# A change to a kernel

A Trainium2 kernel in raw Bass. Each change is traced through the code before it is run; then its result is given, and at the end why.

## The inputs

From the reference program:

~~~python
D_MODEL = 1024
BATCH = 1
SEQ = 256
DEPTH = 2
DEC_BATCH = 8
DEC_SEQ = 1
PAST_LEN = 1024
PAGE_SIZE = 128
HEAD_DIM = 64
DSWA_GROUPS = ((128, 1), (512, 4), (2048, 16))
HEADS_PER_GROUP = 2
A_HEADS = HEADS_PER_GROUP * len(DSWA_GROUPS)
A_WIDTH = A_HEADS * HEAD_DIM
A_OUT = HEADS_PER_GROUP * HEAD_DIM
CONV_WIDTH = 384
CONV_K = 3
C_HEADS = 4
C_DK = 64
C_DV = 64
C_WIDTH = C_HEADS * C_DK
CHUNK = 64
N_BRANCH = 3
D_FF = 4 * D_MODEL
ROPE_THETA = 10000.0
EPS = 1e-6
NEG_BIG = -1e30
LB_FLOOR = 1e-30
IN_COLS = 3 * A_WIDTH + 3 * CONV_WIDTH + 4 * C_WIDTH + N_BRANCH * D_MODEL
kernel_name = 'hybrid_dilated_conv_hgrn2_step'
_drawn_inputs = setup_inputs
def setup_inputs(seed: int = 0) -> dict:
    key = jax.random.key(seed)
    ks = jax.random.split(key, 24)
    d = D_MODEL
    def nrm(k, shape, scale=1.0):
        return jax.random.normal(k, shape, jnp.float32) * scale
    def kv_shape(win):
        return (DEPTH, DEC_BATCH, win, 2, HEADS_PER_GROUP, HEAD_DIM)
    return {
        'x_prompt': nrm(ks[0], (BATCH, SEQ, d)),
        'x_sample': nrm(ks[1], (DEC_BATCH, DEC_SEQ, d)),
        'cache_kv_w128': nrm(ks[2], kv_shape(DSWA_GROUPS[0][0])),
        'cache_kv_w512': nrm(ks[3], kv_shape(DSWA_GROUPS[1][0])),
        'cache_kv_w2048': nrm(ks[4], kv_shape(DSWA_GROUPS[2][0])),
        'state_conv': nrm(ks[5], (DEPTH, DEC_BATCH, CONV_K - 1, CONV_WIDTH)),
        'state_hgrn': nrm(ks[6], (DEPTH, DEC_BATCH, C_HEADS, C_DK, C_DV), 0.3),
        'w_in': nrm(ks[7], (DEPTH, d, IN_COLS), d ** -0.5),
        'b_gate': nrm(ks[8], (DEPTH, N_BRANCH * d), 0.1),
        'norm1': 1.0 + nrm(ks[9], (DEPTH, d), 0.05),
        'conv_w': nrm(ks[10], (DEPTH, CONV_K, CONV_WIDTH), CONV_K ** -0.5),
        'hgrn_lb': nrm(ks[11], (DEPTH, C_WIDTH), 0.5),
        'hgrn_norm': 1.0 + nrm(ks[12], (DEPTH, C_WIDTH), 0.05),
        'w_pa': nrm(ks[13], (DEPTH, A_OUT, d), A_OUT ** -0.5),
        'w_pb': nrm(ks[14], (DEPTH, CONV_WIDTH, d), CONV_WIDTH ** -0.5),
        'w_pc': nrm(ks[15], (DEPTH, C_WIDTH, d), C_WIDTH ** -0.5),
        'w_o': nrm(ks[16], (DEPTH, d, d), d ** -0.5),
        'norm2': 1.0 + nrm(ks[17], (DEPTH, d), 0.05),
        'w_up': nrm(ks[18], (DEPTH, d, D_FF), d ** -0.5),
        'w_down': nrm(ks[19], (DEPTH, D_FF, d), D_FF ** -0.5),
        'norm_f': 1.0 + nrm(ks[20], (d,), 0.05),
    }
def setup_inputs(seed=0):
    import zlib
    import numpy as np
    out = dict(_drawn_inputs(seed))
    spreads = {}
    factors = {'hgrn_norm': 2.861}
    for name, (base, spread) in spreads.items():
        noise = np.random.default_rng([zlib.crc32(name.encode()), seed]).standard_normal(out[name].shape)
        drawn = base * np.exp(spread * noise) if base else spread * noise
        out[name] = __import__('jax').numpy.asarray(drawn.astype(out[name].dtype))
    for name, factor in factors.items():
        out[name] = (out[name] * factor).astype(out[name].dtype)
    return out
~~~

## The kernel

This version passes the check below. Parts that the changes do not touch are left out, as marked.

~~~python
from contextlib import ExitStack
import numpy as np
import concourse.bass as bass
from concourse import mybir
F32 = mybir.dt.float32
F32R = mybir.dt.float32r
U32 = mybir.dt.uint32
ALU = mybir.AluOpType
ACT = mybir.ActivationFunctionType
AX_X = mybir.AxisListType.X
P = 128
D_MODEL, DEPTH, PROMPT, SAMPLES, PAST = 1024, 2, 256, 8, 1024
TOK = PROMPT + SAMPLES
KT = D_MODEL // P
HD = 64
HALF = P // 2
GROUPS = ((128, 1), (512, 4), (2048, 16))
NG = len(GROUPS)
BAND = 128
D_FF = 4 * D_MODEL
FT = D_FF // P
EPS = 1e-6
LB_FLOOR = 1e-30
NEG = -1e30
SCALE = HD ** -0.5
ROW = 2 * 2 * HD
CT_Q, CT_K, CT_V, CT_HB, CT_GB, CT_GC, CT_CQ, CT_CF, CT_CI, CT_CO, CT_GATE = 0, 3, 6, 9, 12, 15, 18, 20, 22, 24, 26
N_GATE = 24
PAIR_ORDER = [10, 9, 11, 12, 0, 1, 2, 3, 4, 5, 6, 7, 8] + list(range(13, 25))
CT_OF_OUT = [2 * c + h for c in PAIR_ORDER for h in range(2)]
OUT_OF_CT = {ct: o for o, ct in enumerate(CT_OF_OUT)}
BRANCHES, BRANCH_GATE = ((1, 3), (4, 2), (0, 1)), (1, 2, 0)
BT = 6
U_IN, U_O, U_UP, U_DN, UNITS = 0, 58, 66, 98, 130
ALONE = 42
UNIT_KINDS = [("in", o) for o in range(ALONE)]
for _i in range(KT // 2):
    UNIT_KINDS += [("in", ALONE + 2 * _i), ("in", ALONE + 2 * _i + 1), ("br", 2 * _i), ("br", 2 * _i + 1)]
UNIT_OF = {kind: u for u, kind in enumerate(UNIT_KINDS)}
O_IN, O_O, O_UP, O_DN, OUTS = 0, 50, 58, 90, 98
RING = 4
PAIRS = UNITS // 2
LEVELS = [1, 2, 4, 8, 16, 32, 64, 128]
TURNS = (
    ["norm1"]
    + ["values T", "sample values T"]
    + [f"level {i} {h}" for i in range(9) for h in range(2)]
    + ["recurrence", "decayed keys T", "state"]
    + ["sample q T", "sample kv T 0", "sample kv T 1"]
    + ["scores 0 0", "scores 1 0", "scores 0 1", "scores 1 1", "scores 0 2", "scores 1 2"]
# ... lines 51 to 57 left out
TURN = {name: i for i, name in enumerate(TURNS)}
BANK_TURNS = [len(TURNS[b::4]) for b in range(4)]
OTHER_SIGNAL = {f"branch {m} 2" for m in range(KT)}
READY_TURNS = [sum(name not in OTHER_SIGNAL for name in TURNS[b::4]) for b in range(4)]
READY_INDEX = {name: sum(t not in OTHER_SIGNAL for t in TURNS[i % 4:i + 1:4]) for name, i in TURN.items()}
DVE_STEPS, ACT_STEPS, POOL_STEPS = 23, 1, 68
ZW = 256
C_G1, C_G2, C_BG, C_CW, C_HN, C_LB, C_OM, NPAR = 0, 8, 16, 40, 49, 51, 53, 55
K_ONE, K_ID, K_BLK, K_COS, K_SIN, K_DIAG, K_HSEL = 0, 128, 256, 384, 648, 912, 936
NCONST = 936 + 128
def slot(l, u):
    return (l * UNITS + u) % RING
def bank_of(l, o):
    return (l * OUTS + o) % 4
def trunk(nc, io):
    with ExitStack() as ctx:
        def sb(name, shape, dt=F32, stack=ctx):
            return stack.enter_context(nc.sbuf_tensor(name, shape, dt))
        def sem(name):
            return ctx.enter_context(nc.semaphore(name))
# ... lines 78 to 85 left out
        levels = sb("levels", [P, P + 7 * HALF])
# ... lines 87 to 97 left out
        with ExitStack() as early:
# ... lines 99 to 103 left out
            kg = sb("kg", [P, 2, TOK], stack=early)
            v_tm = sb("v_tm", [P, 2, 2, P], stack=early)
# ... lines 106 to 123 left out
            v_cache = sb("v_cache", [P, SAMPLES, NG, P], stack=early)
            with ExitStack() as s:
                cum_f = sb("cum_f", [P, 2, PROMPT], stack=s)
                suf_f = sb("suf_f", [P, 2, PROMPT], stack=s)
                q_lv = sb("q_lv", [P, 2, 2, PROMPT], stack=s)
                k_lv = sb("k_lv", [P, 2, 2, PROMPT], stack=s)
                att = sb("att", [P, 2, 4, P], stack=s)
                att_far = sb("att_far", [P, 2, 2, P], stack=s)
                k_tm = sb("k_tm", [P, 2, 2, P], stack=s)
                state_s = sb("state_s", [P, SAMPLES, 2, HD], stack=s)
# ... lines 134 to 153 left out
        swapped_qk = gates[:, 4:10, :]
        q_rows = gates[:, 12:24, :].rearrange("p a t -> p (a t)")[:, 0:SAMPLES * NG * P].rearrange(
            "p (b g c) -> p b g c", b=SAMPLES, g=NG)
        ident = consts[:, K_ID:K_ID + P]
        ones = consts[:, K_ONE:K_ONE + P]
        blk = consts[:, K_BLK:K_BLK + P]
        cos = consts[:, K_COS:K_COS + TOK]
# ... lines 161 to 163 left out
        main = [ctx.enter_context(nc.psum_tensor(f"main{i}", [P, 512], F32)) for i in range(4)]
        small = [ctx.enter_context(nc.psum_tensor(f"small{i}", [P, 512], F32)) for i in range(4)]
# ... lines 166 to 188 left out
        sigmoids = sem("sigmoids")
        decays = sem("decays")
        kg_ready = sem("kg_ready")
        att_clear = sem("att_clear")
        v_tm_ready = sem("v_tm_ready")
        v_out, v_rows_in = sem("v_out"), sem("v_rows_in")
        v_s_ready = sem("v_s_ready")
        level_ready = sem("level_ready")
        level_used = sem("level_used")
        masked = sem("masked")
        far_ready = sem("far_ready")
# ... lines 200 to 203 left out
        final_keys = sem("final_keys")
# ... lines 205 to 247 left out
        waits_over = sem("waits_over")
        def use_bank(pe, l, name):
            i = TURN[name]
            pe.wait_ge(bank_taken[i % 4], l * BANK_TURNS[i % 4] + i // 4 + 1)
            return small[i % 4]
        def done(ins, name):
            ins.then_inc(bank_ready[TURN[name] % 4], 1)
        def take(eng, l, name):
            b = TURN[name] % 4
            eng.wait_ge(bank_ready[b], l * READY_TURNS[b] + READY_INDEX[name])
            return small[b]
        def taken(ins, name):
            ins.then_inc(bank_taken[TURN[name] % 4], 1)
        def after_taken(eng, l, name):
            i = TURN[name]
            eng.wait_ge(bank_taken[i % 4], l * BANK_TURNS[i % 4] + i // 4 + 2)
        def wait_ends(eng):
            eng.sem_inc(waits_over, 1)
        def unit_done(eng, l, u):
            eng.wait_ge(w_used, l * UNITS + 4 + u + 1)
        def z_ready(eng, l, ct):
            eng.wait_ge(out_taken, l * OUTS + 4 + OUT_OF_CT[ct] + 1)
        def x_ready(eng, l, n, m=KT - 1):
            eng.wait_ge(out_taken, l * OUTS + 4 + (0, O_O + m + 1, O_DN + m + 1)[n])
        def stepper(eng, semaphore, l, total):
            count = [0]
            def step(ins):
                count[0] += 1
                ins.then_inc(semaphore, 1)
                eng.wait_ge(semaphore, l * total + count[0])
            def check(fewer=0):
                assert count[0] == total - fewer, (semaphore, count[0])
            return step, check
        def raw_slot(p):
            return (p + 2) % 3 if p < U_UP // 2 else (p - U_UP // 2) % 2
        PIECES = [(0, slice(2 * i, 2 * i + 2)) for i in range(4)] + [(1, slice(4 * i, 4 * i + 4)) for i in range(2)]
        PIECE_DONE = {3: 2, 5: 4}
        def piece_source(i):
            p, ks = PIECES[i]
            first = PAIR_ORDER[p] * 2 * P
            return io["w_in"][bass.ds(0, 1), :, first:first + 2 * P].rearrange("a (k p) n -> p (a k) n", p=P)[:, ks, :]
        def piece_raw(i):
            p, ks = PIECES[i]
            return raw[:, raw_slot(p), ks, :]
        def piece_of(w, i):
            p, ks = PIECES[i]
            return w[:, 2 * p:2 * p + 2, ks, :].rearrange("p u k n -> p k u n")
        def square_of(k):
            return gates[:, 10 + k, :]
        def raw_landings(l, p):
            slots = [raw_slot(q) for q in range(PAIRS)]
            return l * slots.count(raw_slot(p)) + slots[:p + 1].count(raw_slot(p)) - (raw_slot(p) in (raw_slot(0), raw_slot(1)))
        def raw_of(u, k=KT):
            return raw[:, raw_slot(u // 2), 0:k, (u % 2) * P:(u % 2) * P + P]
        STORES, STATE_STORES = 10, 6
        WARM = 12
        SHIFTS = 56
# ... lines 305 to 310 left out
            def weights(p, src, first, k=KT):
                if first is not None:
                    sp.wait_ge(w_lo_ready, first)
                    wait_ends(sp)
                sp.dma_start(raw[:, raw_slot(p), 0:k, :], src).then_inc(raw_landed[raw_slot(p)], 16)
            def columns(w, l, first):
                return io[w][bass.ds(l, 1), :, bass.ds(first, 2 * P)].rearrange("a (k p) n -> p (a k) n", p=P)
            def piece(i):
                sp.dma_start(piece_raw(i), piece_source(i)).then_inc(piece_landed[i], 16)
            def pair(l, p):
                first = l * UNITS + 2 * p
                kind, n = UNIT_KINDS[2 * p] if p < U_O // 2 else ("o", 2 * p - U_O)
                if kind == "in":
                    weights(p, columns("w_in", l, PAIR_ORDER[n // 2] * 2 * P), first)
                elif kind == "br":
                    weights(p, columns("w_br", l, n * P), first, k=BT)
                else:
                    weights(p, columns("w_o", l, n * P), first)
            def store(dst, src, signal=stored):
                sp.dma_start(dst, src).then_inc(signal, 16)
            def shift(l, g, b, first, rows):
                win = GROUPS[g][0]
                n = 16 if rows % 16 == 0 else rows
                src = io[f"cache{g}"][bass.ds(l, 1), bass.ds(b, 1), first + 1:first + 1 + rows]
                dst = io[f"kvs{g}"][bass.ds(l, 1), bass.ds(b, 1), first:first + rows]
                assert first + rows <= win - 1
                sp.dma_start(dst.rearrange("l b (n r) c -> (l b n) (r c)", n=n),
                             src.rearrange("l b (n r) c -> (l b n) (r c)", n=n)).then_inc(shifted, 16)
# ... lines 339 to 480 left out
        def _(pe):
            def first_products():
                pe.wait_ge(setup_done, 1)
                for _ in range(WARM):
                    pe.matmul(small[3][:, 0:P], zeros[:, 0:P], zeros[:, 0:P], start=True, stop=True)
            def first_units():
                for i, (p, ks) in enumerate(PIECES):
# ... lines 488 to 497 left out
                    for u in us:
# ... lines 499 to 501 left out
                        if k == KT - 1:
                            mm.then_inc(w_used, 1)
            def unit_lo_last(u, out):
                pe.wait_ge(w_hi_ready, u + 1)
                for k in range(KT):
                    pe.matmul(out[:, 0:TOK], w_hi[:, u % RING, k, :], h_hi[:, k, :], start=k == 0, stop=False)
                    pe.matmul(out[:, 0:TOK], w_hi[:, u % RING, k, :], h_lo[:, k, :], start=False, stop=False)
                pe.wait_ge(w_lo_ready, u + 5)
                for k in range(KT):
                    last = pe.matmul(out[:, 0:TOK], w_lo[:, u % RING, k, :], h_hi[:, k, :], start=False,
                                     stop=k == KT - 1)
                return last
            def unit(slot, out, rhs_hi, rhs_lo, k0, nk, wk0=0, start=True, stop=True, per_k=None):
                for k in range(nk):
                    if per_k is not None:
                        per_k(k)
                    wh, wl = w_hi[:, slot, wk0 + k, :], w_lo[:, slot, wk0 + k, :]
                    rh, rl = rhs_hi[:, k0 + k, :], rhs_lo[:, k0 + k, :]
                    pe.matmul(out[:, 0:TOK], wh, rh, start=start and k == 0, stop=False)
                    pe.matmul(out[:, 0:TOK], wh, rl, start=False, stop=False)
                    last = pe.matmul(out[:, 0:TOK], wl, rh, start=False, stop=stop and k == nk - 1)
                return last
            def sum_squares(l, name, n):
                pe.wait_ge(sq_ready, l * 2 + n + 1)
                bank = use_bank(pe, l, name)
                done(pe.matmul(bank[:, 0:TOK], ones, sq_sum[:, :], start=True, stop=True), name)
            def transposes(l, name, parts):
                bank = use_bank(pe, l, name)
                for col, src in parts:
                    k, n = src.shape[0], src.size() // src.shape[0]
                    mm = pe.transpose(bank[0:n, col:col + k], src, ident[0:k, 0:k])
                done(mm, name)
            def level(l, i):
                if i:
                    pe.wait_ge(level_ready, l * 8 + i)
                else:
                    pe.wait_ge(kg_ready, l + 1)
                    z_ready(pe, l, CT_CQ + 1)
                def operands(hp, h):
                    rows = slice(h * HD, (h + 1) * HD)
                    if i:
                        return k_lv[rows, i % 2, hp, :], q_lv[rows, i % 2, hp, :]
                    return kg[rows, hp, 0:PROMPT], z[rows, CT_CQ + hp, 0:PROMPT]
                def queries(qq, tb):
                    if not i:
                        return qq[:, tb * P:tb * P + P]
                    return qq[:, tb * P:tb * P + P].rearrange("p (n s t) -> p n s t", s=2, t=LEVELS[i - 1])[:, :, 1, :]
                w = HALF if i else P
                early = P - LEVELS[i - 1] if 0 < i < 8 else P
                banks = [use_bank(pe, l, f"level {i} {h}") for h in range(2)]
                for hp in range(2):
                    for tb in range(2 if i < 8 else 1):
                        for h in range(2):
                            kk, qq = operands(hp, h)
                            if i == 8:
                                out, kk, qq = banks[h][:, hp * P:hp * P + P], kk[:, 0:P], qq[:, P:2 * P]
                            else:
                                c = (hp * 2 + tb) * w
                                out, kk, qq = banks[h][0:early, c:c + w], kk[:, tb * P:tb * P + early], queries(qq, tb)
                            mm = pe.matmul(out, kk, qq, start=True, stop=True)
                            if hp == 1 and (i == 8 or tb == 1):
                                done(mm, f"level {i} {h}")
            def scores(l, j, gs):
                banks = [use_bank(pe, l, f"scores {h} {j}") for h in range(2)]
                qs, n = (slice(0, P), P) if j == 0 else (slice(P, 2 * P), PROMPT)
                for i, g in enumerate(gs):
                    for h in range(2):
                        rows = slice(h * HD, (h + 1) * HD)
                        mm = pe.matmul(banks[h][:, i * n:(i + 1) * n], z[rows, CT_Q + g, qs], z[rows, CT_K + g, 0:n],
                                       start=True, stop=True)
                        if g == gs[-1]:
                            done(mm, f"scores {h} {j}")
# ... lines 574 to 589 left out
            def norm1_squares(l):
                if l:
                    sum_squares(l, "norm1", 0)
                    return
                pe.wait_ge(ones_set, 1)
                pe.wait_ge(sq_ready, 1)
                bank = use_bank(pe, l, "norm1")
                pe.matmul(bank[:, 0:TOK], ones, sq_sum[:, :], start=True, stop=False)
                pe.wait_ge(late_squares, 1)
                done(pe.matmul(bank[:, 0:TOK], ones, sq[:, :], start=False, stop=True), "norm1")
            def between(l, u):
# ... lines 601 to 606 left out
                if 7 <= u < 16:
                    level(l, u - 7)
                if u == 17:
                    pe.wait_ge(masked, l * 16 + 16)
                    pe.wait_ge(far_ready, 2 * l + 2)
                    pe.wait_ge(v_tm_ready, l + 1)
                    bank = use_bank(pe, l, "recurrence")
                    for hp in range(2):
                        for h in range(2):
                            rows = slice(h * HD, (h + 1) * HD)
                            c = hp * PROMPT
                            pe.matmul(bank[rows, c:c + P], v_tm[:, 0, hp, rows], att[:, h, hp * 2, :],
                                      start=True, stop=True)
                            pe.matmul(bank[rows, c + P:c + 2 * P], v_tm[:, 0, hp, rows], att_far[:, h, hp, :],
                                      start=True, stop=False)
                            mm = pe.matmul(bank[rows, c + P:c + 2 * P], v_tm[:, 1, hp, rows], att[:, h, hp * 2 + 1, :],
                                           start=False, stop=True)
                    done(mm, "recurrence")
                    pe.wait_ge(final_keys, l + 1)
                    transposes(l, "decayed keys T", [((tb * 2 + hp) * P, q_lv[:, 1, hp, tb * P:tb * P + P])
                                                     for tb in range(2) for hp in range(2)])
                if u == 18:
                    pe.wait_ge(k_tm_ready, l + 1)
# ... lines 630 to 721 left out
            for l in range(DEPTH):
                for u, (kind, n) in enumerate(UNIT_KINDS):
# ... lines 724 to 731 left out
                    if kind == "in":
                        pe.wait_ge(out_taken, l * OUTS + n + 1)
                        per_k = None
                        if n == 0:
                            per_k = lambda k: pe.wait_ge(h_ready, l * 2 * KT + k + 1)
                        if l and n == 1:
                            per_k = lambda k: norm1_squares(l) if k == 3 else None
# ... lines 739 to 741 left out
                    for j, (k0, nk) in enumerate(BRANCHES):
# ... lines 743 to 746 left out
                        if j < 2:
                            done(mm, f"branch {n} {j}")
                    mm.then_inc(w_used, 1)
                early = KT - 3
                for ms, k0, nk in (((0, 1), 0, early), ((0, 1), early, KT - early), (range(2, KT), 0, KT)):
                    for m in ms:
                        u = U_O + m
                        if k0 == 0:
                            pe.wait_ge(w_lo_ready, l * UNITS + u + 5)
                            pe.wait_ge(out_taken, l * OUTS + O_O + m + 1)
                        per_k = (lambda k: pe.wait_ge(mix_lo_ready, l * KT + k0 + k + 1)) if m == 0 else None
                        mm = unit(slot(l, u), main[bank_of(l, O_O + m)], mix_hi, mix_lo, k0, nk, wk0=k0, start=k0 == 0,
                                  stop=k0 + nk == KT, per_k=per_k)
                        if k0 + nk == KT:
                            mm.then_inc(w_used, 1)
                for j in range(4):
                    u = U_UP + j
# ... lines 764 to 766 left out
                    if j == 0:
                        per_k = lambda k: pe.wait_ge(h_ready, l * 2 * KT + KT + k + 1)
                    if j == 1:
                        per_k = lambda k: sum_squares(l, "norm2", 1) if k == 2 else None
# ... lines 771 to 795 left out
        def _(act):
            def split_hi(l, u, k=KT, need=None, landed=None):
                act.wait_ge(raw_landed[raw_slot(u // 2)], (raw_landings(l, u // 2) if landed is None else landed) * 16)
                act.wait_ge(w_used, l * UNITS + u + 1 if need is None else need)
                act.activation(w_hi[:, slot(l, u), 0:k, :], raw_of(u, k), ACT.Copy).then_inc(w_hi_ready, 1)
            def piece_split_hi(i):
                act.wait_ge(piece_landed[i], 16)
                act.activation(piece_of(w_hi, i), piece_raw(i).rearrange("p k (u n) -> p k u n", u=2), ACT.Copy)\
                   .then_inc(piece_hi, 1)
                if i in PIECE_DONE:
                    act.wait_ge(piece_hi, i + 1)
                    act.sem_inc(w_hi_ready, 2)
            def norm_hi(l, n, k):
                if n == 0:
                    act.wait_ge(x_in[k // 2], 16)
                else:
                    x_ready(act, l, n, k)
                g = (C_G1, C_G2, C_G1)[n]
                act.activation(h_hi[:, k, :], x[:, k, :], ACT.Copy, scale=cur[:, g + k:g + k + 1]).then_inc(h_hi_ready, 1)
            def norm_std(l, n):
                name = ("norm1", "norm2")[n]
                bank = take(act, l, name)
                act.activation(rstd[:, :], bank[:, 0:TOK], ACT.Sqrt, bias=eps[:, 0:1],
                               scale=1.0 / D_MODEL).then_inc(std_ready, 1)
                act.wait_ge(std_ready, l * 2 + n + 1)
                act.sem_inc(bank_taken[TURN[name] % 4], 1)
            def copy_bank(l, name, dst, src_of, signal):
                bank = take(act, l, name)
                act.activation(dst, src_of(bank), ACT.Copy).then_inc(signal, 1)
            def between(l, u, step, freed):
                if u == 2:
                    z_ready(act, l, CT_CF + 1)
                    step(act.activation(kg[:, :, :], z[:, CT_CF:CT_CF + 2, :], ACT.Sigmoid, scale=-1.0))
                    act.activation(z[:, CT_CF:CT_CF + 2, :], z[:, CT_CF:CT_CF + 2, :], ACT.Sigmoid)\
                       .then_inc(sigmoids, 1)
                if u == 8:
                    z_ready(act, l, CT_CO + 1)
                    act.activation(o_c[:, :, :], z[:, CT_CO:CT_CO + 2, :], ACT.Sigmoid).then_inc(sigmoids, 1)
                if u == 8:
# ... lines 835 to 845 left out
                            act.activation(swapped_qk[own, c0:c1, :], z[other, CT_Q + c0:CT_Q + c1, :], ACT.Copy)\
                               .then_inc(halves_swapped, 1)
                if u == 16:
                    for h in range(2):
                        copy_bank(l, f"level 8 {h}", att_far[:, h, :, :].rearrange("p a c -> p (a c)"),
                                  lambda b: b[:, 0:2 * P], far_ready)
                        freed(f"level 8 {h}", far_ready, 2 * l + h + 1)
                if u == 18:
                    copy_bank(l, "decayed keys T", k_tm[:, :, :, :].rearrange("p t h c -> p (t h c)"),
                              lambda b: b[:, :], k_tm_ready)
# ... lines 856 to 910 left out
                if u == 37:
                    act.wait_ge(yb_ready, l + 1)
                    act.activation(y_hi[:, 1:4, :], z[:, CT_GB:CT_GB + 3, :], ACT.Copy).then_inc(y_hi_ready, 1)
                    act.wait_ge(yc_ready, 2 * l + 2)
                    act.activation(y_hi[:, 4:6, :], o_c[:, :, :], ACT.Copy).then_inc(y_hi_ready, 1)
                if u == 38:
                    copy_bank(l, "sample attend", s_att[:, :], lambda b: b[:, 0:2 * P], s_att_ready)
                    freed("sample attend", s_att_ready, l + 2)
                if u == 41:
                    act.wait_ge(ya_ready, l * 2 + 2)
                    act.activation(y_hi[:, 0, :], y_a[:, :], ACT.Copy).then_inc(y_hi_ready, 1)
            def square(k):
                act.activation(square_of(k), x[:, k, :], ACT.Square).then_inc(squared, 1)
# ... lines 924 to 930 left out
            for l in range(DEPTH):
                step, check_steps = stepper(act, act_step, l, ACT_STEPS)
                def freed(name, signal, value):
                    act.wait_ge(signal, value)
                    act.sem_inc(bank_taken[TURN[name] % 4], 1)
                if l == 0:
# ... lines 937 to 944 left out
                    act.dma_start(consts[:, K_ID:NCONST], io["consts"][:, K_ID:NCONST]).then_inc(consts_in, 16)
                    act.dma_start(levels[:, :], io["levels"]).then_inc(levels_in, 16)
                    norm_std(l, 0)
                    split_hi(l, 4)
# ... lines 949 to 984 left out
                with act.Fori(0, FT // 4) as i:
                    for j in range(4):
# ... lines 987 to 990 left out
                        act.activation(a_hi[:, bass.ds(i * 4 + j, 1), :].rearrange("p a t -> p (a t)"),
                                       a_full[:, j, :], ACT.Copy).then_inc(a_hi_ready, 1)
                        v = U_UP + j + 4
                        split_hi(l, v, need=l * UNITS + i * 4 + v + 1,
# ... lines 995 to 1010 left out
        def _(dve):
            def split_lo(l, u, k=KT, ready=None):
                dve.wait_ge(w_hi_ready, l * UNITS + u + 1 if ready is None else ready)
                dve.tensor_tensor(w_lo[:, slot(l, u), 0:k, :], raw_of(u, k), w_hi[:, slot(l, u), 0:k, :].bitcast(F32),
                                  ALU.subtract).then_inc(w_lo_ready, 1)
            def piece_split_lo(i):
                dve.wait_ge(piece_hi, i + 1)
                dve.tensor_tensor(piece_of(w_lo, i), piece_raw(i).rearrange("p k (u n) -> p k u n", u=2),
                                  piece_of(w_hi, i).bitcast(F32), ALU.subtract).then_inc(piece_lo, 1)
                if i in PIECE_DONE:
                    dve.wait_ge(piece_lo, i + 1)
                    dve.sem_inc(w_lo_ready, 2)
            def norm_lo(l, n, k):
                g = (C_G1, C_G2, C_G1)[n]
                dve.wait_ge(h_hi_ready, l * 2 * KT + n * KT + k + 1)
                dve.scalar_tensor_tensor(h_lo[:, k, :], x[:, k, :], cur[:, g + k:g + k + 1],
                                         h_hi[:, k, :].bitcast(F32), ALU.mult, ALU.subtract).then_inc(h_ready, 1)
            def last_tile(l):
                dve.wait_ge(w_used, l * UNITS + 4)
                dve.tensor_tensor(x[:, KT - 1, :], main[bank_of(l - 1, OUTS - 1)][:, 0:TOK], x[:, KT - 1, :], ALU.add)\
                   .then_inc(out_taken, 1)
            def evacuate(l, o):
                unit_done(dve, l, UNIT_OF["in", o])
                ct = CT_OF_OUT[o]
                dst = z[:, ct, :] if ct < CT_GATE else gates[:, ct - CT_GATE, :]
                dve.tensor_tensor(dst, main[bank_of(l, o)][:, 0:TOK], rstd[:, :], ALU.mult).then_inc(out_taken, 1)
            dve.sem_inc(w_lo_ready, 4)
            dve.sem_inc(a_ready, 4)
# ... lines 1039 to 1042 left out
            def bounds_max():
                dve.wait_ge(hlb_in, 16)
                dve.tensor_tensor(lb_tmp[:, 0, :], hlb[:, 0, :], hlb[:, 1, :], ALU.max).then_inc(lb_step, 1)
                dve.wait_ge(lb_step, 1)
                for d in range(DEPTH):
                    ins = dve.tensor_tensor(lb_tmp[:, 1 + d, :], hlb[:, d, :], lb_tmp[:, 0, :], ALU.subtract)
                ins.then_inc(lb_ready, 1)
# ... lines 1050 to 1069 left out
            for l in range(DEPTH):
                step, check_steps = stepper(dve, dve_step, l, DVE_STEPS)
                def norm_inverse(n):
                    dve.wait_ge(std_ready, l * 2 + n + 1)
                    step(dve.reciprocal(rstd[:, :], rstd[:, :]))
                def mask_level(i):
                    if i == 0:
                        dve.wait_ge(levels_in, 16)
                        dve.wait_ge(att_clear, l + 1)
                    for h in range(2):
                        name = f"level {i} {h}"
                        bank = take(dve, l, name)
                        wait_ends(dve)
                        if i:
                            half = LEVELS[i - 1]
                            early, n, c = P - half, HALF // half, P + (i - 1) * HALF
                            dst = att[0:early, h, :, :].rearrange("p a (n s t) -> p a n s t", s=2, t=half)[:, :, :, 1, :]
                            mask = levels[0:early, c:c + HALF].rearrange("p (n t) -> p n t", n=n)
                            src = bank[0:early, 0:4 * HALF].rearrange("p (a n t) -> p a n t", a=4, n=n)
                            mask = mask.unsqueeze(1).to_broadcast([early, 4, n, half])
                        else:
                            dst, mask = att[:, h, :, :], levels[:, 0:P].unsqueeze(1).to_broadcast([P, 4, P])
                            src = bank[:, :].rearrange("p (a c) -> p a c", a=4)
                        ins = dve.copy_predicated(dst, mask.bitcast(U32), src)
                        ins.then_inc(masked, 1)
                        dve.wait_ge(masked, l * 16 + 2 * i + h + 1)
                        dve.sem_inc(bank_taken[TURN[name] % 4], 1)
                def mask_scores(j):
                    at, n = ((0, NG * P), (NG * P, 2 * PROMPT), (NG * P + 2 * PROMPT, PROMPT))[j]
                    for h in range(2):
                        name = f"scores {h} {j}"
                        bank = take(dve, l, name)
                        step(dve.scalar_tensor_tensor(probs[:, h, at:at + n], bank[:, 0:n], SCALE, bands[:, at:at + n],
                                                      ALU.mult, ALU.add))
                        dve.sem_inc(bank_taken[TURN[name] % 4], 1)
                def sample_sums(g):
                    dve.wait_ge(s_mult, l * NG + g + 1)
                    n = min(BAND, PAST // GROUPS[g][1])
                    ins = dve.tensor_reduce(sc[0:n, g, :, :],
                                            k_cache[0:n, :, g, :].rearrange("p b (h d) -> p b h d", h=2), AX_X, ALU.add)
                    if n < BAND:
                        ins = dve.memset(sc[n:BAND, g, :, :], NEG / SCALE)
                    return ins
                def new_params():
                    dve.wait_ge(params_in, 16)
                    dve.wait_ge(h_ready, l * 2 * KT + KT)
                    step(dve.tensor_copy(cur[:, :], par[:, bass.ds(l, 1), :].rearrange("p a c -> p (a c)")))
                    dve.sem_inc(layer_params, 1)
                def late_square(k, number):
                    dve.wait_ge(squared, number)
                    if k == KT - 3:
                        return step(dve.tensor_tensor(sq[:, :], square_of(KT // 2), square_of(k), ALU.add))
                    ins = dve.tensor_tensor(sq[:, :], sq[:, :], square_of(k), ALU.add)
                    if k == KT - 1:
                        ins.then_inc(late_squares, 1)
                    else:
                        step(ins)
# ... lines 1127 to 1344 left out
            for k in range(0, KT, 2):
                dve.wait_ge(x_scaled, k + 2)
                dve.tensor_tensor(x[:, k:k + 2, :], (u_relu, a_full)[k // RING][:, k % RING:k % RING + 2, :],
                                  rstd[:, :].unsqueeze(1).to_broadcast([P, 2, TOK]), ALU.mult).then_inc(y_out, 1)
        @block.gpsimd
        def _(pool):
            def squares(step, norm, ready, previous, n=KT):
                for k in range(n):
                    ready(k)
                    if k == 0:
                        previous()
                        step(pool.tensor_tensor(sq_sum[:, :], x[:, k, :], x[:, k, :], ALU.mult))
                        continue
                    step(pool.tensor_tensor(sq[:, :], x[:, k, :], x[:, k, :], ALU.mult))
                    ins = pool.tensor_tensor(sq_sum[:, :], sq_sum[:, :], sq[:, :], ALU.add)
                    if k < n - 1:
                        step(ins)
                ins.then_inc(sq_ready, 1)
            def clear_early():
                pool.memset(att[:, :, :, :].rearrange("p a b c -> p (a b c)"), 0.0).then_inc(att_clear, 1)
                pool.memset(q_heads[:, :, :, :].rearrange("p a b c -> p (a b c)"), 0.0)
                pool.memset(k_lv[:, :, :, :].rearrange("p a h t -> p (a h t)"), 0.0)
            pool_start, _ = stepper(pool, pool_setup, 0, 0)
            clear_early()
            pool.memset(ones, 1.0).then_inc(ones_set, 1)
# ... lines 1370 to 1377 left out
            for l in range(DEPTH):
# ... lines 1379 to 1382 left out
                    clear_early()
                step(pool.memset(suf_f[:, :, :].rearrange("p a b -> p (a b)"), 1.0))
                pool.wait_ge(decays, l + 1)
                z_ready(pool, l, CT_CQ + 1)
                for i, half in enumerate(LEVELS, 1):
                    if i >= 3:
                        take(pool, l, f"level {i - 2} 1")
                    def halves(t, s, half=half):
                        return t.rearrange("p h (n s t) -> p h n s t", s=2, t=half)[:, :, :, s, :]
                    pool.tensor_tensor(halves(q_lv[:, i % 2, :, :], 1), halves(z[:, CT_CQ:CT_CQ + 2, 0:PROMPT], 1),
                                       halves(cum_f[:, :, :], 1), ALU.mult)
                    step(pool.tensor_tensor(halves(k_lv[:, i % 2, :, :], 0), halves(kg[:, :, 0:PROMPT], 0),
                                            halves(suf_f[:, :, :], 0), ALU.mult))
                    pool.sem_inc(level_ready, 1)
                    suf = suf_f[:, :, :].rearrange("p h (n s t) -> p (h n) s t", s=2, t=half)
                    cum = cum_f[:, :, :].rearrange("p h (n s t) -> p (h n) s t", s=2, t=half)
# ... lines 1399 to 1401 left out
                    if i < 8:
                        step(pool.tensor_tensor(cum[:, :, 1, :], cum[:, :, 1, :],
                                                cum[:, :, 0, half - 1:half].to_broadcast([P, n, half]), ALU.mult))
                take(pool, l, "level 7 1")
                pool.tensor_tensor(q_lv[:, 1, :, :], kg[:, :, 0:PROMPT], suf_f[:, :, :], ALU.mult).then_inc(final_keys, 1)
                pool.wait_ge(sigmoids, 2 * l + 2)
                pool.tensor_tensor(z[:, CT_CO:CT_CO + 2, :], z[:, CT_CO:CT_CO + 2, :], o_c[:, :, :], ALU.mult)\
                    .then_inc(silu_ready, 1)
# ... lines 1410 to 1453 left out
                def mix_half(m):
                    pool.wait_ge(mix_hi_ready, l * KT + m + 1)
                    pool.tensor_tensor(mix_lo[:, m, :], mix[:, m % 2, :], mix_hi[:, m, :].bitcast(F32),
                                       ALU.subtract).then_inc(mix_lo_ready, 1)
# ... lines 1458 to 1479 left out
    half = HD // 2
# ... lines 1481 to 1492 left out
def band_masks():
    out = []
    for q0, n in ((0, P), (P, PROMPT)):
        for win, dil in GROUPS:
            q = q0 + np.arange(P)[:, None]
            k = np.arange(n)[None, :]
            ok = (k <= q) & ((q - k) % dil == 0) & (q - k <= win)
            out.append(np.where(ok, 0.0, NEG))
    return np.concatenate(out, 1).astype(np.float32)
def level_masks():
    s, t = np.arange(P)[:, None], np.arange(P)[None, :]
    out = [s == t]
    for half in LEVELS[:-1]:
        late = (t[0] % (2 * half) >= half).nonzero()[0]
        out.append(((s // (2 * half) == t // (2 * half)) & (s % (2 * half) < half))[:, late])
    return np.concatenate(out, 1).astype(np.float32)
def kernel(x_prompt, x_sample, cache_kv_w128, cache_kv_w512, cache_kv_w2048, state_conv, state_hgrn,
# ... lines 1510 to 1512 left out
    A = np.ascontiguousarray
    def columns(a):
        a = np.asarray(a)
        return a.reshape(DEPTH, -1, P).transpose(2, 0, 1)
# ... lines 1517 to 1540 left out
    io = {n: nc.dram_tensor(f"in_{n}", a.shape, mybir.dt.from_np(a.dtype), kind="ExternalInput").ap()
          for n, a in arrays.items()}
    io |= {n: nc.dram_tensor(f"out_{n}", s, F32, kind="ExternalOutput").ap() for n, s in outs.items()}
    io["v_scratch"] = nc.dram_tensor("v_scratch", (SAMPLES, 2 * P), F32, kind="Internal").ap()
    io["q_scratch"] = nc.dram_tensor("q_scratch", (SAMPLES, NG * P), F32, kind="Internal").ap()
# ... lines 1546 to 1555 left out
~~~

## The check

Each version is built for the chip and then run in the instruction-level simulator with its race detector on. The run must end, and the outputs must be finite and agree with the reference within bounds. A version can fail by a data race, a semaphore race, a deadlock, NaN or inf, wrong values, a read of memory that it has not written, or a refusal by the build. The simulator fills memory that was never written with NaN and refuses most reads of bytes that still belong to an earlier tile.

## Change 1, to the kernel above

~~~diff
--- before.py
+++ after.py
@@ -44,7 +44,8 @@
 TURNS = (
     ["norm1"]
     + ["values T", "sample values T"]
-    + [f"level {i} {h}" for i in range(9) for h in range(2)]
+    + ["level 0 0", "level 0 1"]
+    + [f"level {i}" for i in range(1, 9)]
     + ["recurrence", "decayed keys T", "state"]
     + ["sample q T", "sample kv T 0", "sample kv T 1"]
     + ["scores 0 0", "scores 1 0", "scores 0 1", "scores 1 1", "scores 0 2", "scores 1 2"]
@@ -125,9 +126,9 @@
             with ExitStack() as s:
                 cum_f = sb("cum_f", [P, 2, PROMPT], stack=s)
                 suf_f = sb("suf_f", [P, 2, PROMPT], stack=s)
-                q_lv = sb("q_lv", [P, 2, 2, PROMPT], stack=s)
+                q_lv = sb("q_lv", [P, 2, 2, 2, P], stack=s)
                 k_lv = sb("k_lv", [P, 2, 2, PROMPT], stack=s)
-                att = sb("att", [P, 2, 4, P], stack=s)
+                att = sb("att", [P, 4, 2, P], stack=s)
                 att_far = sb("att_far", [P, 2, 2, P], stack=s)
                 k_tm = sb("k_tm", [P, 2, 2, P], stack=s)
                 state_s = sb("state_s", [P, SAMPLES, 2, HD], stack=s)
@@ -154,6 +155,9 @@
         swapped_qk = gates[:, 4:10, :]
         q_rows = gates[:, 12:24, :].rearrange("p a t -> p (a t)")[:, 0:SAMPLES * NG * P].rearrange(
             "p (b g c) -> p b g c", b=SAMPLES, g=NG)
+        q_bd = v_cache[:, :, :, :].rearrange("p b g c -> p (b g c)")[:, 0:4 * PROMPT].rearrange(
+            "p (h a t) -> p h a t", h=2, a=2)
+        final_k = q_lv[:, 1, :, :, :].rearrange("p h a c -> p (h a c)").rearrange("p (a t) -> p a t", a=2)
         ident = consts[:, K_ID:K_ID + P]
         ones = consts[:, K_ONE:K_ONE + P]
         blk = consts[:, K_BLK:K_BLK + P]
@@ -189,6 +193,7 @@
         sigmoids = sem("sigmoids")
         decays = sem("decays")
         kg_ready = sem("kg_ready")
+        q_zeroed, q_bd_ready = sem("q_zeroed"), sem("q_bd_ready")
         att_clear = sem("att_clear")
         v_tm_ready = sem("v_tm_ready")
         v_out, v_rows_in = sem("v_out"), sem("v_rows_in")
@@ -532,35 +537,31 @@
                     mm = pe.transpose(bank[0:n, col:col + k], src, ident[0:k, 0:k])
                 done(mm, name)
             def level(l, i):
-                if i:
-                    pe.wait_ge(level_ready, l * 8 + i)
-                else:
+                if i == 0:
                     pe.wait_ge(kg_ready, l + 1)
-                    z_ready(pe, l, CT_CQ + 1)
-                def operands(hp, h):
-                    rows = slice(h * HD, (h + 1) * HD)
-                    if i:
-                        return k_lv[rows, i % 2, hp, :], q_lv[rows, i % 2, hp, :]
-                    return kg[rows, hp, 0:PROMPT], z[rows, CT_CQ + hp, 0:PROMPT]
-                def queries(qq, tb):
-                    if not i:
-                        return qq[:, tb * P:tb * P + P]
-                    return qq[:, tb * P:tb * P + P].rearrange("p (n s t) -> p n s t", s=2, t=LEVELS[i - 1])[:, :, 1, :]
-                w = HALF if i else P
-                early = P - LEVELS[i - 1] if 0 < i < 8 else P
-                banks = [use_bank(pe, l, f"level {i} {h}") for h in range(2)]
+                    pe.wait_ge(q_bd_ready, l * 2 + 2)
+                    for hp in range(2):
+                        bank = use_bank(pe, l, f"level 0 {hp}")
+                        for tb in range(2):
+                            ts = slice(tb * P, tb * P + P)
+                            mm = pe.matmul(bank[:, tb * 2 * P:(tb + 1) * 2 * P], kg[:, hp, ts], q_bd[:, :, hp, ts],
+                                           start=True, stop=True)
+                        done(mm, f"level 0 {hp}")
+                    return
+                pe.wait_ge(level_ready, l * 8 + i)
+                bank = use_bank(pe, l, f"level {i}")
                 for hp in range(2):
-                    for tb in range(2 if i < 8 else 1):
-                        for h in range(2):
-                            kk, qq = operands(hp, h)
-                            if i == 8:
-                                out, kk, qq = banks[h][:, hp * P:hp * P + P], kk[:, 0:P], qq[:, P:2 * P]
-                            else:
-                                c = (hp * 2 + tb) * w
-                                out, kk, qq = banks[h][0:early, c:c + w], kk[:, tb * P:tb * P + early], queries(qq, tb)
-                            mm = pe.matmul(out, kk, qq, start=True, stop=True)
-                            if hp == 1 and (i == 8 or tb == 1):
-                                done(mm, f"level {i} {h}")
+                    if i == 8:
+                        mm = pe.matmul(bank[:, hp * 2 * P:(hp + 1) * 2 * P], k_lv[:, 0, hp, 0:P], q_lv[:, 0, :, hp, :],
+                                       start=True, stop=True)
+                        continue
+                    early = P - LEVELS[i - 1]
+                    for tb in range(2):
+                        keys = kg[:, hp, :] if i == 1 else k_lv[:, i % 2, hp, :]
+                        c = (hp * 2 + tb) * P
+                        mm = pe.matmul(bank[0:early, c:c + P], keys[:, tb * P:tb * P + early],
+                                       q_lv[:, i % 2, :, hp, tb * HALF:(tb + 1) * HALF], start=True, stop=True)
+                done(mm, f"level {i}")
             def scores(l, j, gs):
                 banks = [use_bank(pe, l, f"scores {h} {j}") for h in range(2)]
                 qs, n = (slice(0, P), P) if j == 0 else (slice(P, 2 * P), PROMPT)
@@ -607,23 +608,23 @@
                 if 7 <= u < 16:
                     level(l, u - 7)
                 if u == 17:
-                    pe.wait_ge(masked, l * 16 + 16)
-                    pe.wait_ge(far_ready, 2 * l + 2)
+                    pe.wait_ge(masked, l * 9 + 9)
+                    pe.wait_ge(far_ready, l + 1)
                     pe.wait_ge(v_tm_ready, l + 1)
                     bank = use_bank(pe, l, "recurrence")
                     for hp in range(2):
                         for h in range(2):
                             rows = slice(h * HD, (h + 1) * HD)
                             c = hp * PROMPT
-                            pe.matmul(bank[rows, c:c + P], v_tm[:, 0, hp, rows], att[:, h, hp * 2, :],
+                            pe.matmul(bank[rows, c:c + P], v_tm[:, 0, hp, rows], att[:, hp * 2, h, :],
                                       start=True, stop=True)
-                            pe.matmul(bank[rows, c + P:c + 2 * P], v_tm[:, 0, hp, rows], att_far[:, h, hp, :],
+                            pe.matmul(bank[rows, c + P:c + 2 * P], v_tm[:, 0, hp, rows], att_far[:, hp, h, :],
                                       start=True, stop=False)
-                            mm = pe.matmul(bank[rows, c + P:c + 2 * P], v_tm[:, 1, hp, rows], att[:, h, hp * 2 + 1, :],
+                            mm = pe.matmul(bank[rows, c + P:c + 2 * P], v_tm[:, 1, hp, rows], att[:, hp * 2 + 1, h, :],
                                            start=False, stop=True)
                     done(mm, "recurrence")
                     pe.wait_ge(final_keys, l + 1)
-                    transposes(l, "decayed keys T", [((tb * 2 + hp) * P, q_lv[:, 1, hp, tb * P:tb * P + P])
+                    transposes(l, "decayed keys T", [((tb * 2 + hp) * P, final_k[:, hp, tb * P:tb * P + P])
                                                      for tb in range(2) for hp in range(2)])
                 if u == 18:
                     pe.wait_ge(k_tm_ready, l + 1)
@@ -828,6 +829,13 @@
                     step(act.activation(kg[:, :, :], z[:, CT_CF:CT_CF + 2, :], ACT.Sigmoid, scale=-1.0))
                     act.activation(z[:, CT_CF:CT_CF + 2, :], z[:, CT_CF:CT_CF + 2, :], ACT.Sigmoid)\
                        .then_inc(sigmoids, 1)
+                if u == 5:
+                    z_ready(act, l, CT_CQ + 1)
+                    act.wait_ge(q_zeroed, l + 1)
+                    for h in range(2):
+                        rows = slice(h * HD, (h + 1) * HD)
+                        act.activation(q_bd[rows, h, :, :], z[rows, CT_CQ:CT_CQ + 2, 0:PROMPT], ACT.Copy)\
+                           .then_inc(q_bd_ready, 1)
                 if u == 8:
                     z_ready(act, l, CT_CO + 1)
                     act.activation(o_c[:, :, :], z[:, CT_CO:CT_CO + 2, :], ACT.Sigmoid).then_inc(sigmoids, 1)
@@ -846,10 +854,9 @@
                             act.activation(swapped_qk[own, c0:c1, :], z[other, CT_Q + c0:CT_Q + c1, :], ACT.Copy)\
                                .then_inc(halves_swapped, 1)
                 if u == 16:
-                    for h in range(2):
-                        copy_bank(l, f"level 8 {h}", att_far[:, h, :, :].rearrange("p a c -> p (a c)"),
-                                  lambda b: b[:, 0:2 * P], far_ready)
-                        freed(f"level 8 {h}", far_ready, 2 * l + h + 1)
+                    copy_bank(l, "level 8", att_far[:, :, :, :].rearrange("p a h c -> p (a h c)"),
+                              lambda b: b[:, :], far_ready)
+                    freed("level 8", far_ready, l + 1)
                 if u == 18:
                     copy_bank(l, "decayed keys T", k_tm[:, :, :, :].rearrange("p t h c -> p (t h c)"),
                               lambda b: b[:, :], k_tm_ready)
@@ -1076,23 +1083,24 @@
                     if i == 0:
                         dve.wait_ge(levels_in, 16)
                         dve.wait_ge(att_clear, l + 1)
-                    for h in range(2):
-                        name = f"level {i} {h}"
+                    for hp in range(1 if i else 2):
+                        name = f"level {i}" if i else f"level 0 {hp}"
                         bank = take(dve, l, name)
                         wait_ends(dve)
                         if i:
                             half = LEVELS[i - 1]
                             early, n, c = P - half, HALF // half, P + (i - 1) * HALF
-                            dst = att[0:early, h, :, :].rearrange("p a (n s t) -> p a n s t", s=2, t=half)[:, :, :, 1, :]
+                            dst = att[0:early, :, :, :].rearrange("p a h (n s t) -> p (a h) n s t", s=2, t=half)[:, :, :, 1, :]
                             mask = levels[0:early, c:c + HALF].rearrange("p (n t) -> p n t", n=n)
-                            src = bank[0:early, 0:4 * HALF].rearrange("p (a n t) -> p a n t", a=4, n=n)
-                            mask = mask.unsqueeze(1).to_broadcast([early, 4, n, half])
+                            src = bank[0:early, :].rearrange("p (a n t) -> p a n t", a=8, n=n)
+                            mask = mask.unsqueeze(1).to_broadcast([early, 8, n, half])
                         else:
-                            dst, mask = att[:, h, :, :], levels[:, 0:P].unsqueeze(1).to_broadcast([P, 4, P])
+                            dst = att[:, hp * 2:hp * 2 + 2, :, :].rearrange("p a h c -> p (a h) c")
+                            mask = levels[:, 0:P].unsqueeze(1).to_broadcast([P, 4, P])
                             src = bank[:, :].rearrange("p (a c) -> p a c", a=4)
                         ins = dve.copy_predicated(dst, mask.bitcast(U32), src)
                         ins.then_inc(masked, 1)
-                        dve.wait_ge(masked, l * 16 + 2 * i + h + 1)
+                        dve.wait_ge(masked, l * 9 + (i + 2 if i else hp + 1))
                         dve.sem_inc(bank_taken[TURN[name] % 4], 1)
                 def mask_scores(j):
                     at, n = ((0, NG * P), (NG * P, 2 * PROMPT), (NG * P + 2 * PROMPT, PROMPT))[j]
@@ -1363,6 +1371,7 @@
             def clear_early():
                 pool.memset(att[:, :, :, :].rearrange("p a b c -> p (a b c)"), 0.0).then_inc(att_clear, 1)
                 pool.memset(q_heads[:, :, :, :].rearrange("p a b c -> p (a b c)"), 0.0)
+                pool.memset(q_bd.rearrange("p h a t -> p (h a t)"), 0.0).then_inc(q_zeroed, 1)
                 pool.memset(k_lv[:, :, :, :].rearrange("p a h t -> p (a h t)"), 0.0)
             pool_start, _ = stepper(pool, pool_setup, 0, 0)
             clear_early()
@@ -1383,16 +1392,21 @@
                     clear_early()
                 step(pool.memset(suf_f[:, :, :].rearrange("p a b -> p (a b)"), 1.0))
                 pool.wait_ge(decays, l + 1)
-                z_ready(pool, l, CT_CQ + 1)
+                pool.wait_ge(q_bd_ready, l * 2 + 2)
                 for i, half in enumerate(LEVELS, 1):
                     if i >= 3:
-                        take(pool, l, f"level {i - 2} 1")
+                        take(pool, l, f"level {i - 2}")
                     def halves(t, s, half=half):
                         return t.rearrange("p h (n s t) -> p h n s t", s=2, t=half)[:, :, :, s, :]
-                    pool.tensor_tensor(halves(q_lv[:, i % 2, :, :], 1), halves(z[:, CT_CQ:CT_CQ + 2, 0:PROMPT], 1),
-                                       halves(cum_f[:, :, :], 1), ALU.mult)
-                    step(pool.tensor_tensor(halves(k_lv[:, i % 2, :, :], 0), halves(kg[:, :, 0:PROMPT], 0),
-                                            halves(suf_f[:, :, :], 0), ALU.mult))
+                    late = cum_f[:, :, :].rearrange("p a (n s t) -> p (a n) s t", s=2, t=half)[:, :, 1, :]
+                    scaled = pool.tensor_tensor(
+                        q_lv[:, i % 2, :, :, :].rearrange("p h a (n t) -> p h (a n) t", t=half),
+                        q_bd.rearrange("p h a (n s t) -> p h (a n) s t", s=2, t=half)[:, :, :, 1, :],
+                        late.unsqueeze(1).to_broadcast([P, 2, PROMPT // half, half]), ALU.mult)
+                    if i > 1:
+                        scaled = pool.tensor_tensor(halves(k_lv[:, i % 2, :, :], 0), halves(kg[:, :, 0:PROMPT], 0),
+                                                    halves(suf_f[:, :, :], 0), ALU.mult)
+                    step(scaled)
                     pool.sem_inc(level_ready, 1)
                     suf = suf_f[:, :, :].rearrange("p h (n s t) -> p (h n) s t", s=2, t=half)
                     cum = cum_f[:, :, :].rearrange("p h (n s t) -> p (h n) s t", s=2, t=half)
@@ -1402,8 +1416,8 @@
                     if i < 8:
                         step(pool.tensor_tensor(cum[:, :, 1, :], cum[:, :, 1, :],
                                                 cum[:, :, 0, half - 1:half].to_broadcast([P, n, half]), ALU.mult))
-                take(pool, l, "level 7 1")
-                pool.tensor_tensor(q_lv[:, 1, :, :], kg[:, :, 0:PROMPT], suf_f[:, :, :], ALU.mult).then_inc(final_keys, 1)
+                take(pool, l, "level 7")
+                pool.tensor_tensor(final_k, kg[:, :, 0:PROMPT], suf_f[:, :, :], ALU.mult).then_inc(final_keys, 1)
                 pool.wait_ge(sigmoids, 2 * l + 2)
                 pool.tensor_tensor(z[:, CT_CO:CT_CO + 2, :], z[:, CT_CO:CT_CO + 2, :], o_c[:, :, :], ALU.mult)\
                     .then_inc(silu_ready, 1)
~~~

### Trace

**Step 1. The hunks in order.**
- `TURNS`: eighteen level turns become ten, "level 0 0", "level 0 1" and "level 1" to "level 8".
- Buffers: `q_lv` becomes `[P, 2, 2, 2, P]`, and `att` becomes `[P, 4, 2, P]`.
- Views: `q_bd` covers the first 1024 columns of `v_cache`; `final_k` covers `q_lv[:, 1]`.
- Semaphores: `q_zeroed` and `q_bd_ready` are new.
- PE `level`: both heads share one matmul with 128 contraction rows against a block-diagonal query.
- PE recurrence: the waits become `masked` l*9+9 and `far_ready` l+1, with reordered `att` and `att_far` indices.
- ACT: a copy into `q_bd` at u == 5, and one level 8 copy.
- DVE `mask_level`: one bank per level after level 0.
- Pool: one more memset, and new level operands, waits and `final_k`.

**Step 2. Do later turns change banks?** The indices were 3 to 20 for levels, so "recurrence" was 21. It is now 13. The shift of 8 is a multiple of four, so every later turn keeps its bank. Level 0 takes banks 3 and 0, levels 1 to 7 take banks 1, 2, 3, 0, 1, 2, 3, and level 8 takes bank 0. "level 1" is index 5 and waits for `bank_taken[1]` at 5//4+1 = 2 in layer 0. Its predecessor there is "values T", index 1, which waits for 1. `BANK_TURNS` and `READY_TURNS` are derived from the list, so layer 1 follows.

**Step 3. One done and one taken per turn?** PE calls `done(mm, f"level 0 {hp}")` twice and `done(mm, f"level {i}")` once. DVE frees levels 0 to 7, and ACT frees "level 8" through `freed`. Pool takes names "level 1" to "level 7", all of which exist. The counts balance.

**Step 4. Masked values.** Level 0 gives counts 1 and 2 through `hp + 1`. Level 1 gives 3, level 4 gives 6 and level 7 gives 9 through `i + 2`. The recurrence waits for l*9+9. `far_ready` rises once per layer, and both of its waits say l+1. These agree in layer 1 too: 10, 11, 12, up to 18.

**Step 5. Level 0 layout.** For each hp and tb, `kg[:, hp, ts]` is [128, 128], and `q_bd[:, :, hp, ts]` is [128, 2, 128], filling 256 columns. The bank holds (tb, h, t), 512 floats, exactly one 2 KiB bank. The destination `att[:, hp * 2:hp * 2 + 2]` merged over (a h) is (tb, h, c). Both matmuls use `start=True` on disjoint columns. The Trainium skill's PSUM page says that clears bits and not data, and nothing accumulates here, so the first product survives.

**Step 6. Are the heads kept apart by the block diagonal?** `q_bd[rows, h]` receives rows of head h only; the other 64 rows come from the memset. Contraction over 128 rows therefore adds zeros times finite keys. The zeros persist because the later Pool operations write `q_lv`, never `q_bd`.

**Step 7. Query compaction.** At half = 1, `q_lv[:, 1]` is viewed [P, 2, 256, 1], the source is [P, 2, 256, 1], and `late` is broadcast to [P, 2, 256, 1]. At half = 8 all are [P, 2, 32, 8]. At half = 128 all are [P, 2, 2, 128]. The merge of (a n) is uniform: 128 is the stride of a in `q_lv`, and 256 in `q_bd` and `cum_f`. Each token block has 64 late queries, so `tb * HALF` selects the right ones for levels 1 to 7. Level 8 takes all 128 late queries from `q_lv[:, 0, :, hp, :]`, and 8 % 2 = 0.

**Step 8. Mask for levels.** The bank holds (hp, tb, h, 64): eight groups of 64. The destination merges a with h, strides 256 and 128, giving eight uniform groups. At level 1 it is [127, 8, 64, 1], at level 4 [120, 8, 8, 8], at level 7 [64, 8, 1, 64]. Mask, source and destination match at each. Only one input is in PSUM. `att_far` is (hp, h, c), equal to the level 8 bank order, and the recurrence indexes `att_far[:, hp, h, :]` and `att[:, hp * 2 + 1, h, :]`, which agree.

**Step 9. Is level 1 right without scaled keys?** `suf_f` is memset to 1.0 before the loop, so the product at i = 1 was `kg` itself. PE has already waited for `kg_ready` at level 0. `k_lv[:, 1]` keeps its zeros until i = 3, and columns from late halves are masked anyway. The key write at i = 3 follows `take(pool, l, "level 1")`.

**Step 10. Reuse of `q_lv`.** i = 3 overwrites slot 1 after level 1 is ready, i = 8 overwrites slot 0 after level 6, and `final_k` overwrites slot 1 after level 7. Level 8 reads slot 0. `final_k` is (a, t) with 256 columns each, so the four transposes see the old contents.

**Step 11. Step counts.** At i = 1 the stepped instruction is the query product; later it is the key product. That remains one step per level, so `POOL_STEPS` stands. At i > 1 the query product precedes it in Pool's queue, and each core handles the same sixteen partitions in both.

**Step 12. Ordering and deadlock around `q_bd`.** Pool's memset increments `q_zeroed`; ACT waits l+1, then makes two copies; PE and Pool wait l*2+2. ACT also waits for `z_ready(act, l, CT_CQ + 1)`. `PAIR_ORDER` puts tile 19 at output 3, so at u == 5 its evacuation depends on earlier units only. Pool loses its own `z_ready`, but ACT's wait covers it, and Pool no longer reads the CQ tiles there. In layer 1 the memset sits in the existing `clear_early`, whose preceding waits are left out.

**Step 13. Does `v_cache` hold something else while `q_bd` lives?** The view occupies samples 0 to 2, from the setup memset through Pool's product at i = 8. The cache values arrive by DMA, and the waits before that load are left out. A load after a unit whose weights ACT splits past u == 16 would be ordered, because ACT there waits for level 8, which needs `level_ready` at 8. A load issued earlier would race or destroy the queries. No printed line decides, so this remains a risk without being a finding. The same applies to the previous layer's readers before the second memset.

**Step 14. Operands.** ACT copies keep start partitions 0 and 64 on both sides. Pool touches SBUF only. `q_lv` stays at 1024 floats per partition, so space does not grow.

**Step 15. Forecast.** Layout, counts, bank order and slot reuse all close. The riskiest new access is the zeroing and filling of `q_bd` inside `v_cache`. Its own chain closes with `act.wait_ge(q_zeroed, l + 1)` and `pool.wait_ge(q_bd_ready, l * 2 + 2)`, while its separation from the cache load rests on left-out lines. A pass is forecast; if it fails, a data race on `v_cache` is the likeliest way.

Verdict before the run: it passes the check (chance of passing: 76 in 100).

### Result

The version passed the check. It also gave the right result on a Trainium2 chip.

## Why change 1 passed

A near version failed with a data race:

~~~text
RaceCondition: Serialization hazard (Pool instruction with Q7 core 4 writing SBUF partitions 64-79 then Pool instruction with Q7 core 0 writing SBUF partitions 64-79): the earlier instruction is Pool instruction #6 and engine Pool is only synchronized with Pool instructions through #4 when the current instruction issues; two Q7 cores both reading, or both writing, the same 16 SBUF partitions at the same time can corrupt data and hang the Pool engine (seen on trn2 hardware). Make the Pool engine wait for the earlier instruction's completion before it issues the current one.
Earlier instruction:
I-8870 :  PL Memset out=[dt.float32@q_heads_set:[[48, 128], [1, 48]]] mode=Const constant=0 
[cut]
~~~

From that version to this one:

~~~diff
--- before.py
+++ after.py
@@ -540,5 +540,4 @@
                 if i == 0:
                     pe.wait_ge(kg_ready, l + 1)
-                    pe.wait_ge(q_zeroed, l * 2 + 2)
                     pe.wait_ge(q_bd_ready, l * 2 + 2)
                     for hp in range(2):
@@ -833,4 +832,5 @@
                 if u == 5:
                     z_ready(act, l, CT_CQ + 1)
+                    act.wait_ge(q_zeroed, l + 1)
                     for h in range(2):
                         rows = slice(h * HD, (h + 1) * HD)
@@ -1372,7 +1372,5 @@
                 pool.memset(att[:, :, :, :].rearrange("p a b c -> p (a b c)"), 0.0).then_inc(att_clear, 1)
                 pool.memset(q_heads[:, :, :, :].rearrange("p a b c -> p (a b c)"), 0.0)
-                for h in range(2):
-                    other = slice((1 - h) * HD, (2 - h) * HD)
-                    pool.memset(q_bd[other, h, :, :].rearrange("p a t -> p (a t)"), 0.0).then_inc(q_zeroed, 1)
+                pool.memset(q_bd.rearrange("p h a t -> p (h a t)"), 0.0).then_inc(q_zeroed, 1)
                 pool.memset(k_lv[:, :, :, :].rearrange("p a h t -> p (a h t)"), 0.0)
             pool_start, _ = stepper(pool, pool_setup, 0, 0)
~~~

The place most easily broken is the zeroing of `q_bd` in `clear_early()`, between two other Pool memsets with no wait. The line that keeps it right is `pool.memset(q_bd.rearrange("p h a t -> p (h a t)"), 0.0).then_inc(q_zeroed, 1)`. Its operand starts at partition 0 and spans 128, like the `att`, `q_heads` and `k_lv` memsets around it, so each Q7 core keeps its own 16 partitions.

The near version zeroed only the off-diagonal halves, `q_bd[other, h, :, :]`. For h = 0, `other` is partitions 64 to 127. Cores are counted from the operand's start, so core 0 writes 64-79, which core 4 writes in the `q_heads` memset before it. The message names exactly those cores, that partition range and the `q_heads_set` memset; the later instruction is cut, and is likely the h = 0 memset. The rule comes from the message; the Trainium skill adds that consecutive Pool instructions are no barrier between cores.

The full memset also covers rows that ACT fills, so `act.wait_ge(q_zeroed, l + 1)` must precede ACT's copies, and it does.

The trace in hindsight. The forecast was right. Steps 2 to 10 decided it, by recounting banks, `masked` values and layouts. Step 11 applies the Q7-core question only to the two level products ("each core handles the same sixteen partitions in both"); the added memset's start partition, where the near version failed, was never tested against its neighbours, and step 14 says of Pool only that it touches SBUF. Steps 12 and 13 rest on left-out lines for what precedes the second `clear_early()` and for the `v_cache` load. The run reported no race there, which settles those doubts for the checker.

To carry over. When a memset is added between Pool instructions that no wait separates, check that its operand starts at the same partition as its neighbours', since Q7 cores are counted from that start and a half starting at 64 puts core 0 on partitions that core 4 is still writing.
